# A change to a kernel

A Trainium2 kernel in raw Bass. Each change is traced through the code before it is run; then its result is given, and at the end why.

## The inputs

From the reference program:

~~~python
D_MODEL = 2048
BATCH = 1
SEQ = 512
DEPTH = 1
DEC_BATCH = 8
DEC_SEQ = 8
PAST_LEN = 2048
PAGE_SIZE = 128
D_CONV = D_MODEL // 2
CONV_GROUPS = 8
CONV_W = 31
HEAD_DIM = 128
N_HEADS = (D_MODEL // 2) // HEAD_DIM
N_KV_HEADS = 2
D_ATTN = N_HEADS * HEAD_DIM
D_MIX = D_CONV + D_ATTN
KV_W = N_KV_HEADS * HEAD_DIM
N_IDX_HEADS = 16
IDX_DIM = 64
TOPK_MAX = 256
Q_BLOCK = 128
ROPE_THETA = 10000.0
D_FF = 5632
FFN_CONV_W = 3
EPS = 1e-6
IN_SIZES = [D_CONV, D_CONV, D_ATTN, KV_W, KV_W, N_IDX_HEADS * IDX_DIM, IDX_DIM, N_IDX_HEADS]
IN_SPLITS = [sum(IN_SIZES[:i + 1]) for i in range(len(IN_SIZES) - 1)]
N_IN = sum(IN_SIZES)
kernel_name = 'hymba_conformer_dsa_convffn_step'
_drawn_inputs = setup_inputs
def setup_inputs(seed: int = 0) -> dict:
    key = jax.random.key(seed)
    ks = jax.random.split(key, 32)
    f32 = jnp.float32
    nrm = lambda k, shp, s: jax.random.normal(k, shp, f32) * s
    n_pages = PAST_LEN // PAGE_SIZE
    n_used = DEC_BATCH * n_pages
    n_pool = n_used + max(1, n_used // 4)
    page_table = jax.random.permutation(ks[0], n_pool)[:n_used].reshape(DEC_BATCH, n_pages).astype(jnp.int32)
    D = D_MODEL
    return {
        'x_prompt': nrm(ks[1], (BATCH, SEQ, D), 1.0),
        'x_sample': nrm(ks[2], (DEC_BATCH, DEC_SEQ, D), 1.0),
        'cache_k': nrm(ks[3], (DEPTH, n_pool, PAGE_SIZE, N_KV_HEADS, HEAD_DIM), 1.0),
        'cache_v': nrm(ks[4], (DEPTH, n_pool, PAGE_SIZE, N_KV_HEADS, HEAD_DIM), 1.0),
        'cache_kidx': nrm(ks[5], (DEPTH, n_pool, PAGE_SIZE, IDX_DIM), 1.0),
        'state_conv': nrm(ks[6], (DEPTH, DEC_BATCH, CONV_W - 1, D_CONV), 0.5),
        'state_ffn': nrm(ks[7], (DEPTH, DEC_BATCH, FFN_CONV_W - 1, 2 * D_FF), 1.0),
        'page_table': page_table,
        'c_prompt': nrm(ks[8], (BATCH, D), 1.0),
        'c_sample': nrm(ks[9], (DEC_BATCH, D), 1.0),
        'norm1': 1.0 + nrm(ks[10], (DEPTH, D), 0.02),
        'w_ada': nrm(ks[11], (DEPTH, D, 6 * D), 0.5 * D ** -0.5),
        'b_ada': nrm(ks[12], (DEPTH, 6 * D), 0.02),
        'w_in': nrm(ks[13], (DEPTH, D, N_IN), D ** -0.5),
        'g_q': 1.0 + nrm(ks[14], (DEPTH, HEAD_DIM), 0.02),
        'g_k': 1.0 + nrm(ks[15], (DEPTH, HEAD_DIM), 0.02),
        'w_dw_a': nrm(ks[16], (DEPTH, CONV_W, D_CONV), CONV_W ** -0.5),
        'b_dw_a': nrm(ks[17], (DEPTH, D_CONV), 0.02),
        'gn_g': 1.0 + nrm(ks[18], (DEPTH, D_CONV), 0.02),
        'gn_b': nrm(ks[19], (DEPTH, D_CONV), 0.02),
        'g_o': 1.0 + nrm(ks[20], (DEPTH, HEAD_DIM), 0.02),
        'w_out': nrm(ks[21], (DEPTH, D_MIX, D), D_MIX ** -0.5),
        'norm2': 1.0 + nrm(ks[22], (DEPTH, D), 0.02),
        'w_up': nrm(ks[23], (DEPTH, D, 2 * D_FF), D ** -0.5),
        'w_dw_f': nrm(ks[24], (DEPTH, FFN_CONV_W, 2 * D_FF), FFN_CONV_W ** -0.5),
        'b_dw_f': nrm(ks[25], (DEPTH, 2 * D_FF), 0.02),
        'w_down': nrm(ks[26], (DEPTH, D_FF, D), D_FF ** -0.5),
    }
def setup_inputs(seed=0):
    import zlib
    import numpy as np
    out = dict(_drawn_inputs(seed))
    spreads = {}
    factors = {'g_q': 8.0,
     'g_k': 2.809,
     'b_dw_a': 8.0,
     'gn_g': 38.73,
     'gn_b': 37.044,
     'g_o': 27.162,
     'norm2': 7.809,
     'b_dw_f': 8.0}
    for name, (base, spread) in spreads.items():
        noise = np.random.default_rng([zlib.crc32(name.encode()), seed]).standard_normal(out[name].shape)
        drawn = base * np.exp(spread * noise) if base else spread * noise
        out[name] = __import__('jax').numpy.asarray(drawn.astype(out[name].dtype))
    for name, factor in factors.items():
        out[name] = (out[name] * factor).astype(out[name].dtype)
    return out
~~~

## The kernel

This version passes the check below. Parts that the changes do not touch are left out, as marked.

~~~python
import numpy as np
import concourse.bass as bass
from concourse import mybir
from contextlib import ExitStack
F32 = mybir.dt.float32
F32R = mybir.dt.float32r
BF16 = mybir.dt.bfloat16
I32 = mybir.dt.int32
ACT = mybir.ActivationFunctionType
ALU = mybir.AluOpType
AX = mybir.AxisListType
D, SEQ, DB, DS = 2048, 512, 8, 8
NS = DB * DS
T = SEQ + NS
TH = T // 2
KT = D // 128
PAGES, PG = 16, 128
PAST = PAGES * PG
POOL = 160
HD, NH, NKV = 128, 8, 2
NIH, IDXD = 16, 64
DFF = 5632
FT = DFF // 128
CW = 31
NC = 9
# ... lines 26 to 28 left out
NEW = PAST + DS
PADK = PAST + NS
K_PROMPT, K_DEC = 128, 256
# ... lines 32 to 38 stand in the diff
U_QKV = U_MIX + 8 * 12
U_ADB = U_QKV + 12 * 2
U_OUT = U_ADB + 8 * 8
U_FFN = U_OUT + 16 * 2
ADA1, ADA2, ADA3 = 64, 64, 64
def const_table():
    cols, parts, at = {}, [], 0
# ... lines 46 to 52 left out
    def rot(d, n):
        r = np.zeros((n, n), np.float32)
        for m in range(n):
            lo = m % d < d // 2
# ... lines 57 to 70 left out
    scale = IDXD ** -0.5 * NIH ** -0.5
# ... lines 72 to 97 left out
class Tally:
    def __init__(self, base, i=0, per=0):
        self.base, self.i, self.per = base, i, per
        self.whole = ADA1 if base < U_QKV else ADA1 + ADA2 if base < U_ADB else ADA1 + ADA2 + ADA3
        self.whole_per = 8 if U_MIX <= base < U_QKV else 0
    def slot(self, k, n):
        assert self.per % n == 0
        return (self.base + k) % n
    def turn(self, k, n):
        return (self.base + k) // n + self.i * (self.per // n)
    def index(self, k):
        return self.base - self.whole + k + self.i * (self.per - self.whole_per)
class Chain:
    def __init__(self, eng, sem):
        self.eng, self.sem, self.n, self.sym, self.held = eng, sem, 0, 0, 0
# ... lines 113 to 118 left out
    def hold(self, ins):
        self.raise_(ins)
        self.held = self.n
    def catch(self):
        self.eng.wait_ge(self.sem, self.held + self.sym)
    def enter(self, i, start, per):
        self.start_n, self.per = self.n, per
        self.sym = (i - start) * per
    def leave(self, turns):
        assert self.n - self.start_n == self.per, ("raises a turn", self.n - self.start_n, self.per)
        self.n = self.start_n + turns * self.per
        self.sym = 0
def layer_program(nc, x_prompt, x_sample, cache_k, cache_v, cache_kidx, state_conv, state_ffn, page_table,
# ... lines 132 to 134 left out
    V, A, G = nc.vector, nc.scalar, nc.gpsimd
    mm, tr = nc.tensor.matmul, nc.tensor.transpose
    ctx = ExitStack()
    with ctx:
        def sb(name, shape, dt=F32):
            return ctx.enter_context(nc.sbuf_tensor(name, shape, dt))
        def at(offset, name, shape, dt=F32):
            with ExitStack() as inner:
                if offset:
                    inner.enter_context(nc.sbuf_tensor(f"below_{name}", [128, offset // 4], F32))
                return inner.enter_context(nc.sbuf_tensor(name, shape, dt))
        def sem(name):
            return ctx.enter_context(nc.semaphore(name))
        ident_t = sb("ident", [128, 128])
        ident = ident_t[:, :]
# ... lines 150 to 154 left out
        vT = sb("vT", [128, 8, 128])
# ... lines 156 to 163 left out
        tmp = sb("tmp", [128, 2, T])
        sq = sb("sq", [128, 2, T])
# ... lines 166 to 172 stand in the diff
        b8 = sb("b8", [NS, 8])
        small = sb("small", [128, 8, 8])
        ptab = sb("ptab", [1, DB * PAGES], I32)
        Osb = tmp[:, :, :].rearrange("p a b -> p (a b)")[:, 0:1024]
        TB = T * 4
        XB = KT * TB
        XH = at(0, "XH", [128, KT, T], F32R)
        XL = at(XB, "XL", [128, KT, T], F32R)
        o_c = 2 * XB
        n_small = cols["small"][1]
        cst = at(o_c, "cst", [128, n_small])
        o_tab = o_c + -(-n_small * 4 // 32) * 32
# ... lines 185 to 188 left out
        o_w = -(-(o_sc + 6144 + NEW * 4) // 32) * 32
# ... lines 190 to 193 left out
        xT = at(o_w, "xT", [128, KT, T])
# ... lines 195 to 222 left out
        PTd = at(o_tab + PADK * 4, "PTd", [128, PAGES + 1, NS])
        Pm = at(65536, "Pm", [128, 2, 512])
# ... lines 225 to 239 stand in the diff
        def pair(n, rows=128):
            return ps_all[0:rows, n:n + 2, 0:TH]
# ... lines 242 to 245 left out
        def cc(name, rows=128):
# ... lines 247 to 250 left out
        B_DWA, GN_G, GN_B, G_Q, G_K, G_O = 32, 40, 48, 56, 57, 58
# ... lines 252 to 257 left out
        s_hi, s_lo, s_used, s_au = sem("s_hi"), sem("s_lo"), sem("s_used"), sem("s_au")
# ... lines 259 to 263 left out
        s_sq, s_ssq, s_sqr = sem("s_sq"), sem("s_ssq"), sem("s_sqr")
        s_adr, s_adt, s_ade = sem("s_adr"), sem("s_adt"), sem("s_ade")
        s_ht, s_hh, s_X = sem("s_ht"), sem("s_hh"), sem("s_X")
# ... lines 267 to 287 left out
        s_dq, s_dy = sem("s_dq"), sem("s_dy")
        s_dos, s_dosq = sem("s_dos"), sem("s_dosq")
        s_x2 = [sem(f"s_xb{n}") for n in range(2)]
        s_x2t, s_x2e = sem("s_x2t"), sem("s_x2e")
# ... lines 292 to 302 stand in the diff
        def rows(ap, tiles):
            return ap.rearrange("(k p) n -> p k n", k=tiles)
# ... lines 305 to 322 left out
        def _(sp):
            def taken(n):
                sp.wait_ge(s_lo, n + 1)
            def multiplied(n):
                sp.wait_ge(s_au, n + 1)
            def weight(u, k, src, width):
                sp.dma_start(raw[:, u.slot(k, 4), :].rearrange("p (k n) -> p k n", n=width), src)\
                    .then_inc(s_raw[u.slot(k, 4)], 16)
            def chunk(u, k, mat, col, width=128, before=None):
                for h in range(2):
                    if before:
                        before(h)
                    else:
                        taken(u.index(k + h) - 4)
                    s = u.slot(k + h, 4)
                    sp.dma_start(raw[:, s, 0:8 * width].rearrange("p (k n) -> p k n", n=width),
                                 rows(mat[h * 1024:h * 1024 + 1024, bass.ds(col, width)], 8)).then_inc(s_raw[s], 16)
# ... lines 340 to 416 left out
            sp.wait_ge(s_doe, DB)
            for n in range(5):
                w(sp, s_x2t, 4 * (n - 1))
                src = x_prompt[0, n * 128:n * 128 + 128, :] if n < 4 else x_sample.rearrange("b t d -> (b t) d")
                sp.dma_start(xN2[0:128 if n < 4 else NS, n % 2, :], src).then_inc(s_x2[n % 2], 16)
            for c in range(2):
                chunk(Tally(U_OUT), 2 * c, wout, 128 * c, before=lambda h: multiplied(ADA1 + ADA2 + ADA3 - 4 + 2 * c + h))
# ... lines 424 to 486 stand in the diff
            G.memset(csT[:, :, NC:], 0.0).then_inc(s_ready, 1)
            def lo(u, k, n, width=1024):
                for m in range(k, k + n):
                    pool.wait_ge(s_hi, u.index(m) + 1)
                    G.tensor_tensor(wlo[:, u.slot(m, 2), 0:width], raw[:, u.slot(m, 4), 0:width],
                                    whi[:, u.slot(m, 2), 0:width].bitcast(F32), ALU.subtract).then_inc(s_lo, 1)
# ... lines 493 to 499 left out
            with pool.Fori(0, 8) as i:
                lo(Tally(U_MIX, i, 12), 0, 4)
                pool.wait_ge(s_ae, i + 1)
                pool.dma_start(nconv_s[0, :, 22:30, bass.ds(i * 128, 128)], cvs[:, 0, :]).then_inc(s_ao, 16)
                pool.dma_start(nconv_p[0, 0, :, bass.ds(i * 128, 128)], cvs[0:30, 1, :]).then_inc(s_ao, 16)
            with pool.Fori(0, 6) as i:
                lo(Tally(U_QKV, i, 4), 0, 4)
            pool.wait_ge(s_used, Tally(U_OUT).index(0) + 2)
            for b in range(DB):
                w(pool, s_dv, b - 1)
# ... lines 510 to 519 stand in the diff
            a = cols["ident"][0]
            act.dma_start(ident, consts[:, a:a + 128]).then_inc(s_cst, 16)
# ... lines 522 to 535 left out
            for n in range(5):
                src = x_prompt[0, n * 128:n * 128 + 128, :] if n < 4 else x_sample.rearrange("b t d -> (b t) d")
# ... lines 538 to 545 left out
            def hi(u, k, n=1, width=1024):
                for m in range(k, k + n):
                    act.wait_ge(s_raw[u.slot(m, 4)], (u.turn(m, 4) + 1) * 16)
                    act.wait_ge(s_used, u.index(m) + 1)
                    A.activation(whi[:, u.slot(m, 2), 0:width], raw[:, u.slot(m, 4), 0:width], ACT.Copy)\
                        .then_inc(s_hi, 1)
# ... lines 552 to 655 left out
            for u in range(34):
# ... lines 657 to 664 left out
                S = (u // 8 + 1) * 128
# ... lines 666 to 681 left out
            act.wait_ge(s_doe, DB)
            for k in range(KT):
                src = convT[:, k, :] if k < 8 else qT[:, k - 8, :]
                A.activation(XH[:, k, :], src, ACT.Copy).then_inc(s_mh, 1)
            hi(Tally(U_OUT), 0, 4)
# ... lines 687 to 755 stand in the diff
            def unit(u, m, dst, k0, first, last, width=128, kts=8, nn=0, stride=None, opH=None, opL=None, inc=True,
                     operand_from=None):
                stride = stride or width
                s = u.slot(m, 2)
                for k in range(kts):
                    if operand_from is not None:
                        pe.wait_ge(s_X, operand_from + k0 + k + 1)
# ... lines 763 to 774 left out
            def gemm(u, k, slot, rows_=128, operand_from=None):
                for m in range(2):
                    pe.wait_ge(s_lo, u.index(k + m) + 1)
                    unit(u, k + m, pair(2 * slot, rows_), m * 8, m == 0, m == 1, width=rows_, opH=XHt, opL=XLt,
                         operand_from=operand_from)
# ... lines 780 to 1076 left out
            def d_logits(b):
                pe.wait_ge(s_kte, 8 * b + 8)
                for ch in range(5):
                    S = 512 if ch < 4 else NS
# ... lines 1081 to 1140 left out
            def sum_x1(k, slot):
                pe.wait_ge(s_sq, k + (KT + 1))
                for t in range(2):
                    ins = mm(bank(6 + t, 128, 0, TH), ones[:, :], sq[:, slot, t * TH:t * TH + TH],
                             start=isinstance(k, int) and k == 0, stop=isinstance(k, int) and k == KT - 1)
                ins.then_inc(s_ssq, 1)
# ... lines 1147 to 1219 stand in the diff
            dve.wait_ge(s_cst, 48)
            V.tensor_copy(identB[:, :], ident)
# ... lines 1222 to 1226 left out
            for n, r in enumerate([59, 96, 88, 128, 120, 88, 88, 88]):
                if n % 4 == 0:
                    dve.wait_ge(s_vTt, n // 4 + 1)
                last = V.tensor_copy(vT[:, n, 0:r], bank(7 if n < 4 else 6, 128, n % 4 * 128, n % 4 * 128 + r))
                if n % 4 == 3:
                    last.then_inc(s_vTe, 1)
# ... lines 1233 to 1243 stand in the diff
            def modulation(norm, sc):
                link(STT(modA[:, :, :], adaT[:, sc:sc + KT, :], 1.0, norm().unsqueeze(2).to_broadcast([128, KT, NC]),
                         ALU.add, ALU.mult))
            def operand(n0, sh, scaled):
                at0 = n0 * 2 * KT
                for k in range(KT + 1):
                    if scaled and k % 4 == 0 and k < KT:
# ... lines 1251 to 1257 stand in the diff
                        TS(t[:, 0:SEQ], src[:, 0:SEQ], modA[:, k, 0:1], adaT[:, sh + k, 0:1], ALU.mult, ALU.add)
                        link(TT(by8(t[:, SEQ:T]), by8(src[:, SEQ:T]), modA[:, k, 1:].unsqueeze(2).to_broadcast([128, DB, DS]),
# ... lines 1260 to 1269 left out
            for k in range(KT):
                last = TT(xT[:, k, :], xT[:, k, :], rstd[:, :], ALU.mult)
# ... lines 1272 to 1321 left out
            for n in range(48):
                j, h = n // 16, n % 16
                S = (j + 2) * 128
# ... lines 1325 to 1487 left out
            for s in range(32 + 4):
# ... lines 1489 to 1492 left out
                if 0 <= s - 1 < 32:
                    u = s - 1
                    S = (u // 8 + 1) * 128
# ... lines 1496 to 1550 left out
            for k in range(KT):
                src = convT[:, k, :] if k < 8 else qT[:, k - 8, :]
                dve.wait_ge(s_mh, k + 1)
# ... lines 1554 to 1566 stand in the diff
                link.catch()
                TT(row[:, SEQ:T], row[:, SEQ:T], yS[:, :], ALU.add).then_inc(s_out, 1)
                dve.wait_ge(s_out, done)
            with dve.Fori(0, 8) as i:
                link.enter(i, 0, 2)
                for c in range(2):
                    dve.wait_ge(s_used, Tally(U_OUT, i, 4).index(2 * c + 1) + 3)
                    residual(2 * i + c, c, 32, 2 * i + (c + 1), s_x1)
                link.leave(8)
            dve.wait_ge(s_x1, 16)
            modulation(n2, 64)
            dve.wait_ge(s_sqr, 12)
            link(V.reciprocal(rstd[:, :], rstd[:, :]))
# ... lines 1580 to 1658 stand in the diff
_OUTS = [(1, SEQ, D), (DB, DS, D), (1, 1, SEQ, NKV, HD), (1, 1, SEQ, NKV, HD), (1, 1, SEQ, IDXD), (1, 1, CW - 1, D // 2),
         (1, 1, 2, 2 * DFF), (1, DB, DS, NKV, HD), (1, DB, DS, NKV, HD), (1, DB, DS, IDXD), (1, DB, CW - 1, D // 2),
# ... lines 1661 to 1676 left out
~~~

## The check

Each version is built for the chip and then run in the instruction-level simulator with its race detector on. The run must end, and the outputs must be finite and agree with the reference within bounds. A version can fail by a data race, a semaphore race, a deadlock, NaN or inf, wrong values, a read of memory that it has not written, or a refusal by the build. The simulator fills memory that was never written with NaN and refuses most reads of bytes that still belong to an earlier tile. The race detector takes semaphore waits and drains, with what follows from them, as order. Queue order serves between TensorE's matmuls and transposes, except in the row-tile case below; on another engine it does not order a compute instruction's write after an earlier compute instruction's read, whatever the distance. It also counts as data races, when nothing orders them, two engines on one PSUM bank and 32-partition quadrant, reads included; two matmuls from different row tiles of one tiling mode into one bank and quadrant; and two Pool instructions in which different Q7 cores both read or both write the same 16 partitions, the cores being counted from each operand's start partition. A wait on an engine's compute instruction covers its earlier compute instructions. Most reads of SBUF or PSUM bytes last written under another tensor's name are refused, padding included.

## Change 1, to the kernel above

~~~diff
--- before.py
+++ after.py
@@ -32,7 +32,8 @@
 OUTSIDE, TAKEN, TAKEN_LIM, BLOCKED = -1e38, -3e38, -2e38, -1e30
 SCORE_BANKS = (4, 6, 7)
 KID = 8
-NG, GT = 22, 2
+NG, GT = 11, 4
+SN_T = 11
 U_ADA = 0
 U_IDX = U_ADA + 8 * 8
 U_MIX = U_IDX + 9 * 2
@@ -166,7 +167,6 @@
         stage = sb("stage", [128, 512])
         rotG = sb("rotG", [128, 2, 128])
         yS = sb("yS", [128, NS])
-        uS = sb("uS", [128, 2, 2 * DB])
         kS = sb("kS", [NS, 128])
         dum = sb("dum", [128, 1])
         mx8 = sb("mx8", [128, 4, 8])
@@ -225,15 +225,21 @@
         PTs = at(65536 + 4096, "PTs", [128, 2, 512])
         qD = at(o_tab + PADK * 4 + 8192, "qD", [128, DB, NH, DS])
         xN2 = at(o_tab, "xN2", [128, 2, D])
-        gH = at(o_c, "gH", [128, 2, GT, T], F32R)
-        gL = at(o_c + 2 * GT * TB, "gL", [128, 2, GT, T], F32R)
-        o_f = o_w + KT * TB
+        o_x = o_w + 576
+        x1T = at(o_x, "x1T", [128, KT, T])
+        gH = at(o_c, "gH", [128, GT + 1, T], F32R)
+        gL = at(o_c + (GT + 1) * TB, "gL", [128, GT + 1, T], F32R)
+        o_f = o_x + KT * TB
         up = at(o_f, "up", [128, 2, 2 + SEQ])
         us = at(o_f + 4128, "us", [128, 2, DB, 2 + DS])
-        o_g = o_c + 4 * GT * TB
-        sN = at(o_g, "sN", [16, 2, GT * 128])
-        sF = at(o_g + 2048, "sF", [128, 2 * GT, 16])
-        fo = at(o_f + 4800, "fo", [16, 2, 2, GT * 128])
+        sF = at(o_f + 4800, "sF", [128, FT * 2, 2 * DB])
+        uS = at(o_f + 10432, "uS", [128, 2, 2 * GT, 2 * DB])
+        uP = at(o_f + 11456, "uP", [128, 2, 2 * GT, 2])
+        foS = at(o_f + 11584, "foS", [128, 2, 128])
+        foP = at(o_f + 12608, "foP", [4 * GT, 2, 128])
+        sN = at(o_tab, "sN", [128, SN_T * 128])
+        yst = [tmp[:, 0, 0:512], tmp[:, 1, 0:512], sq[:, 0, 0:512], sq[:, 1, 0:512]]
+        yss = stage[0:NS, :].rearrange("p (a c) -> p a c", c=128)
         ps_all = ctx.enter_context(nc.psum_tensor("ps", [128, 8, 512], F32))
         def bank(n, rows=128, c0=0, c1=512):
             return ps_all[0:rows, n, c0:c1]
@@ -292,11 +298,16 @@
         s_mh = sem("s_mh")
         s_x1 = sem("s_x1")
         s_sn, s_snt, s_sne = sem("s_sn"), sem("s_snt"), sem("s_sne")
-        s_g1, s_gl, s_gt, s_g, s_gh = sem("s_g1"), sem("s_gl"), sem("s_gt"), sem("s_g"), sem("s_gh")
-        s_uv, s_fot, s_foe, s_foo = sem("s_uv"), sem("s_fot"), sem("s_foe"), sem("s_foo")
-        s_yt, s_ye, s_yo = sem("s_yt"), sem("s_ye"), [sem("s_yo0"), sem("s_yo1")]
+        s_gl, s_gt, s_g, s_gh = sem("s_gl"), sem("s_gt"), sem("s_g"), sem("s_gh")
+        s_uv, s_t0, s_c3 = sem("s_uv"), sem("s_t0"), sem("s_c3")
+        s_fot, s_foe, s_foo = sem("s_fot"), sem("s_foe"), [sem("s_foo0"), sem("s_foo1")]
+        s_yt, s_ye, s_yo = sem("s_yt"), sem("s_ye"), [sem(f"s_yo{n}") for n in range(4)]
         s_end = sem("s_end")
         block = ctx.enter_context(nc.Block())
+        def slot_of(par, j):
+            return j if j else GT * par
+        def by8(ap):
+            return ap.rearrange("p (b t) -> p b t", t=DS)
         def w(eng, s, v):
             if not isinstance(v, int) or v > 0:
                 eng.wait_ge(s, v)
@@ -424,63 +435,52 @@
             with sp.Fori(1, 8) as i:
                 for c in range(2):
                     chunk(Tally(U_OUT, i, 4), 2 * c, wout, i * 256 + 128 * c)
-            def up_units(u, k, g, q):
-                j, v = q // 2, q % 2
-                chunk(u, k, wup, g * (GT * 128) + (v * DFF + j * 128))
-            def state_load(g):
-                w(sp, s_snt, g)
+            def up_units(u, k, g, j):
                 for v in range(2):
-                    sp.dma_start(sN[:, v, :], state_ffn[0].rearrange("b r c -> (b r) c")
-                                 [:, bass.ds(g * (GT * 128) + v * DFF, GT * 128)]).then_inc(s_sn, 16)
-            def rows_ready(g):
-                sp.wait_ge(s_foe, 2 * g + 2)
-            def down_unit(u, k, g, m, rows_of=None):
+                    chunk(u, k + 2 * v, wup, g * (GT * 128) + (v * DFF + j * 128))
+            def down_unit(u, k, g, m):
                 taken(u.index(k) - 4)
-                if rows_of is not None:
-                    rows_ready(rows_of)
-                weight(u, k, rows(wdn[bass.ds(g * (GT * 128), GT * 128), m * 512:m * 512 + 512], GT), 512)
-            def ffn_out(g):
+                weight(u, k, rows(wdn[bass.ds(g * (GT * 128), GT * 128), m * 256:m * 256 + 256], GT), 256)
+            def ffn_out(g, par):
+                sp.wait_ge(s_foe, g + 1)
                 for v in range(2):
                     cs = bass.ds(g * (GT * 128) + v * DFF, GT * 128)
-                    sp.dma_start(nffn_p[0, 0, :, cs], fo[0:2, 0, v, :]).then_inc(s_foo, 16)
-                    sp.dma_start(nffn_s[0].rearrange("b r c -> (b r) c")[:, cs], fo[:, 1, v, :]).then_inc(s_foo, 16)
-            for q in range(2):
-                up_units(Tally(U_FFN), 2 * q, 0, q)
-            sp.wait_ge(s_x1, KT)
-            state_load(0)
-            for q in range(2, 4):
-                up_units(Tally(U_FFN), 2 * q, 0, q)
-            def group(u, g):
-                state_load(g)
-                for q in range(4):
-                    up_units(u, 3 * q, g, q)
-                    down_unit(u, 3 * q + 2, g - 1, q, rows_of=g - 1 if q == 1 else None)
-                    if q == 1:
-                        ffn_out(g - 1)
-            with sp.Fori(0, 10) as r:
-                group(Tally(U_FFN + 8, r, 24), 2 * r + 1)
-                group(Tally(U_FFN + 20, r, 24), 2 * r + 2)
-            group(Tally(U_FFN + 8 + 240), 21)
-            for m in range(4):
-                down_unit(Tally(U_FFN + 8 + 252), m, 21, m)
-            rows_ready(21)
-            ffn_out(21)
-            for n in range(20):
-                tt, q = n // 4, n % 4
+                    sp.dma_start(nffn_s[0].rearrange("b r c -> (b r) c")[:, cs].rearrange("r (j c) -> j r c", c=128),
+                                 foS[64 * v:64 * v + 64, par, :]).then_inc(s_foo[par], 16)
+                    sp.dma_start(nffn_p[0, 0, :, cs].rearrange("r (j c) -> j r c", c=128),
+                                 foP[8 * v:8 * v + 8, par, :]).then_inc(s_foo[par], 16)
+            for h in range(8):
+                sp.dma_start(sN[16 * h:16 * h + 16, :], state_ffn[0].rearrange("b r c -> (b r) c")
+                             [:, h * SN_T * 128:(h + 1) * SN_T * 128]).then_inc(s_sn, 16)
+            for j in range(GT):
+                up_units(Tally(U_FFN), 4 * j, 0, j)
+            def group(u, g, par):
+                up_units(u, 0, g + 1, 0)
+                for m in range(8):
+                    down_unit(u, 4 + m, g, m)
+                ffn_out(g, par)
+                for j in range(1, GT):
+                    up_units(u, 8 + 4 * j, g + 1, j)
+            with sp.Fori(0, 5) as r:
+                group(Tally(U_FFN + 16, r, 48), 2 * r, 0)
+                group(Tally(U_FFN + 40, r, 48), 2 * r + 1, 1)
+            for m in range(8):
+                down_unit(Tally(U_FFN + 256), m, 10, m)
+            ffn_out(10, 0)
+            for n in range(KT):
                 sp.wait_ge(s_ye, n + 1)
-                if tt < 4:
-                    sp.dma_start(y_p[0, tt * 128:tt * 128 + 128, q * 512:q * 512 + 512], tmp[:, n % 2, 0:512])\
-                        .then_inc(s_yo[n % 2], 16)
-                else:
-                    sp.dma_start(y_s.rearrange("b t d -> (b t) d")[:, q * 512:q * 512 + 512], tmp[0:NS, n % 2, 0:512])\
-                        .then_inc(s_yo[n % 2], 16)
+                cs = slice(n * 128, n * 128 + 128)
+                sp.dma_start(y_p[0, :, cs].rearrange("(t p) c -> p t c", p=128),
+                             yst[n % 4].rearrange("p (t c) -> p t c", c=128)).then_inc(s_yo[n % 4], 16)
+                sp.dma_start(y_s.rearrange("b t d -> (b t) d")[:, cs], yss[:, n % 4, :]).then_inc(s_yo[n % 4], 16)
             sp.wait_ge(s_end, 16)
             sp.wait_ge(s_kio, 32)
             sp.wait_ge(s_ao, 8 * 32)
             sp.wait_ge(s_vo, 4 * 32)
-            sp.wait_ge(s_foo, NG * 64)
-            for n in range(2):
-                sp.wait_ge(s_yo[n], 160)
+            sp.wait_ge(s_foo[0], 6 * 64)
+            sp.wait_ge(s_foo[1], 5 * 64)
+            for n in range(4):
+                sp.wait_ge(s_yo[n], 4 * 32)
         @block.gpsimd
         def _(pool):
             G.memset(ones[:, :], 1.0).then_inc(s_ready, 1)
@@ -510,10 +510,10 @@
                 pages_of(pool, lambda k: Vp[:, b % 2, k, :], cache_v, b, 0, PAGES, s_vp[b % 2])
             with pool.Fori(0, 8) as i:
                 lo(Tally(U_OUT, i, 4), 0, 4)
-            lo(Tally(U_FFN), 0, 8)
-            with pool.Fori(0, 21) as i:
-                lo(Tally(U_FFN + 8, i, 12), 0, 12)
-            lo(Tally(U_FFN + 8 + 252), 0, 4)
+            with pool.Fori(0, 2) as i:
+                lo(Tally(U_FFN, i, 8), 0, 8)
+            with pool.Fori(0, 31) as i:
+                lo(Tally(U_FFN + 16, i, 8), 0, 8)
         @block.scalar
         def _(act):
             act.dma_start(cst[:, :], consts[:, 0:n_small]).then_inc(s_cst, 16)
@@ -687,69 +687,121 @@
             def square_x1(k, slot):
                 act.wait_ge(s_x1, k + 1)
                 act.wait_ge(s_ssq, k + (KT - 1))
-                A.activation(sq[:, slot, :], xT[:, bass.ds(k, 1), :].rearrange("p a t -> p (a t)"), ACT.Square).then_inc(s_sq, 1)
+                A.activation(sq[:, slot, :], x1T[:, bass.ds(k, 1), :].rearrange("p a t -> p (a t)"), ACT.Square).then_inc(s_sq, 1)
             with act.Fori(1, 8) as i:
                 for c in range(2):
                     hi(Tally(U_OUT, i, 4), 2 * c, 2)
                     square_x1(2 * i + (c - 2), c)
+            for half in range(2):
+                act.wait_ge(s_snt, half + 1)
+                if half == 0:
+                    A.activation(sF[:, :, :].rearrange("p (h i) r -> p i h r", i=SN_T)[:, 0:8],
+                                 ps_all[:, 4:6, :].rearrange("p a (i h r) -> p (a i) h r", h=8, r=16), ACT.Copy).then_inc(s_sne, 1)
+                else:
+                    A.activation(sF[:, :, :].rearrange("p (h i) r -> p i h r", i=SN_T)[:, 8:11],
+                                 bank(4, 128, 0, 384).rearrange("p (i h r) -> p i h r", h=8, r=16), ACT.Copy).then_inc(s_sne, 1)
             square_x1(KT - 2, 0)
             square_x1(KT - 1, 1)
             act.wait_ge(s_ssq, 2 * KT)
             A.activation(halves(rstd[:, :]), pair(6), ACT.Sqrt, bias=eps[:, 0:1], scale=1.0 / D).then_inc(s_sqr, 1)
             hi(Tally(U_FFN), 0, 2)
             operand_hi(1)
-            def fo_rows(g, j):
-                act.wait_ge(s_fot, 2 * g + j + 1)
-                if j == 0:
-                    w(act, s_foo, 64 * g)
-                for v in range(2):
-                    A.activation(fo[0:2, 0, v, j * 128:j * 128 + 128], bank(5, 2, v * 256, v * 256 + 128), ACT.Copy)
-                    last = A.activation(fo[0:16, 1, v, j * 128:j * 128 + 128], bank(5, 16, v * 256 + 128, v * 256 + 256),
-                                        ACT.Copy)
-                last.then_inc(s_foe, 1)
+            def up_evac(u, k, g, j, v):
+                e = 8 * g + 2 * j + v
+                ch = g * GT + (j + v * FT)
+                act.wait_ge(s_used, u.index(k) + 3)
+                w(act, s_c3, e - 1)
+                s_ = by8(bank(2 * v + 1, 128, SEQ - TH, TH))
+                A.activation(up[:, v, 2:2 + TH], bank(2 * v, 128, 0, TH), ACT.Copy)
+                A.activation(up[:, v, 2 + TH:], bank(2 * v + 1, 128, 0, SEQ - TH), ACT.Copy)
+                A.activation(us[:, v, :, 2:], s_, ACT.Copy)
+                A.activation(us[:, v, :, 0:2], sF[:, bass.ds(ch, 1), :].rearrange("p a (b r) -> p (a b) r", r=2), ACT.Copy)\
+                    .then_inc(s_uv, 1)
+                act.wait_ge(s_uv, e + 1)
+                if v == 1:
+                    w(act, s_gt, 4 * g + j)
+                bias, tap = vT[:, 2, bass.ds(ch, 1)], vT[:, 5, bass.ds(ch, 1)]
+                A.activation(tmp[:, v, 0:SEQ], up[:, v, 0:SEQ], ACT.Identity, bias=bias, scale=tap)
+                A.activation(by8(tmp[:, v, SEQ:T]), us[:, v, :, 0:DS], ACT.Identity, bias=bias, scale=tap).then_inc(s_t0, 1)
             def silu_gate(g, j):
-                act.wait_ge(s_g1, 2 * g + j + 1)
+                e = 8 * g + 2 * j
+                act.wait_ge(s_c3, e + 1)
+                w(act, s_gh, 4 * g + j)
                 A.activation(sq[:, 0, :], tmp[:, 0, :], ACT.Silu).then_inc(s_gl, 1)
-            def g_hi(g, j, par):
-                act.wait_ge(s_gt, 2 * g + j + 1)
-                A.activation(gH[:, par, j, :], sq[:, 1, :], ACT.Copy).then_inc(s_gh, 1)
-            def group_end(g, par):
-                fo_rows(g, 1)
-                g_hi(g, 1, par)
-            def group(u, g, par, down=True):
-                n = 3 if down else 2
-                if down:
-                    hi(u, 0, 2)
-                    group_end(g - 1, 1 - par)
-                    hi(u, 2, 1)
-                hi(u, n, 2)
-                silu_gate(g, 0)
-                if down:
-                    hi(u, 5, 1)
-                hi(u, 2 * n, 2)
-                fo_rows(g, 0)
-                g_hi(g, 0, par)
-                if down:
-                    hi(u, 8, 1)
-                hi(u, 3 * n, 2)
-                silu_gate(g, 1)
-                if down:
-                    hi(u, 11, 1)
-            group(Tally(U_FFN), 0, 0, down=False)
-            with act.Fori(0, 10) as r:
-                group(Tally(U_FFN + 8, r, 24), 2 * r + 1, 1)
-                group(Tally(U_FFN + 20, r, 24), 2 * r + 2, 0)
-            group(Tally(U_FFN + 8 + 240), 21, 1)
-            hi(Tally(U_FFN + 8 + 252), 0, 2)
-            group_end(21, 1)
-            hi(Tally(U_FFN + 8 + 252), 2, 2)
-            for n in range(20):
-                if n % 2:
-                    act.wait_ge(s_yt, n + 1)
-                    w(act, s_yo[1], 16 * (n // 2))
-                    act.wait_ge(s_ye, n)
-                    r_ = 128 if n < 16 else NS
-                    A.activation(tmp[0:r_, 1, 0:512], bank(4 + n % 4, r_), ACT.Copy).then_inc(s_ye, 1)
+            def g_hi(g, j, slot):
+                act.wait_ge(s_gt, 4 * g + j + 1)
+                A.activation(gH[:, slot, :], sq[:, 1, :], ACT.Copy).then_inc(s_gh, 1)
+            def fo_rows(g, par):
+                act.wait_ge(s_fot, g + 1)
+                w(act, s_foo[par], (g - par) * 32)
+                A.activation(foS[:, par, :], bank(5, 128, 0, 128), ACT.Copy)
+                A.activation(foP[:, par, :], bank(5, 16, 128, 256), ACT.Copy).then_inc(s_foe, 1)
+            def up_pair(u, k, g, j, first=False):
+                hi(u, k + 1)
+                hi(u, k + 2)
+                hi(u, k + 3)
+                up_evac(u, k + 1, g, j, 0)
+                hi(u, k + 4)
+                silu_gate(g, j)
+            u = Tally(U_FFN)
+            for j in range(GT):
+                if j:
+                    hi(u, 4 * j + 1)
+                    up_evac(u, 4 * j - 1, 0, j - 1, 1)
+                    hi(u, 4 * j + 2)
+                    g_hi(0, j - 1, slot_of(0, j - 1))
+                else:
+                    hi(u, 2)
+                hi(u, 4 * j + 3)
+                up_evac(u, 4 * j + 1, 0, j, 0)
+                hi(u, 4 * j + 4)
+                silu_gate(0, j)
+            def group(u, g, par):
+                before = Tally(u.base - 24, u.i, u.per) if u.base > U_FFN + 16 else None
+                for j in range(GT):
+                    k = 8 + 4 * j if j else 0
+                    at_ = k - 1 if j != 1 else 3
+                    hi(u, k + 1)
+                    if j != 1:
+                        up_evac(u, k - 1, g if j == 0 else g + 1, GT - 1 if j == 0 else j - 1, 1)
+                    hi(u, k + 2)
+                    if j != 1:
+                        g_hi(g if j == 0 else g + 1, GT - 1 if j == 0 else j - 1, slot_of(par if j == 0 else 1 - par, GT - 1 if j == 0 else j - 1))
+                    hi(u, k + 3)
+                    up_evac(u, k + 1, g + 1, j, 0)
+                    hi(u, k + 4)
+                    silu_gate(g + 1, j)
+                    if j == 0:
+                        hi(u, 5)
+                        up_evac(u, 3, g + 1, 0, 1)
+                        hi(u, 6)
+                        g_hi(g + 1, 0, slot_of(1 - par, 0))
+                        for m in range(7, 10):
+                            hi(u, m)
+                        fo_rows(g, par)
+                        for m in range(10, 13):
+                            hi(u, m)
+            with act.Fori(0, 5) as r:
+                group(Tally(U_FFN + 16, r, 48), 2 * r, 0)
+                group(Tally(U_FFN + 40, r, 48), 2 * r + 1, 1)
+            u = Tally(U_FFN + 256)
+            hi(u, 1)
+            up_evac(u, -1, 10, 3, 1)
+            g_hi(10, 3, 3)
+            def y_rows(n):
+                act.wait_ge(s_yt, n + 1)
+                w(act, s_yo[n % 4], 32 * (n // 4))
+                A.activation(yst[n % 4], bank(n % 2), ACT.Copy)
+                A.activation(yss[:, n % 4, :], bank(4, NS, n % 4 * 128, n % 4 * 128 + 128), ACT.Copy).then_inc(s_ye, 1)
+            for m in range(2, 8):
+                hi(u, m)
+                if m == 4:
+                    fo_rows(10, 0)
+                if m >= 4:
+                    y_rows(2 * m - 8)
+                    y_rows(2 * m - 7)
+            for n in range(8, KT):
+                y_rows(n)
         @block.tensor
         def _(pe):
             pe.sem_inc(s_used, 2)
@@ -1147,73 +1199,77 @@
             out_turn(1)
             with pe.Fori(2, 8) as i:
                 out_turn(i)
+            pe.wait_ge(s_sn, 128)
+            for i in range(SN_T):
+                if i == 8:
+                    pe.wait_ge(s_sne, 1)
+                ins = tr(bank(4 + i % 8 // 4, 128, i % 4 * 128, i % 4 * 128 + 128), sN[:, i * 128:i * 128 + 128], ident)
+                if i in (7, SN_T - 1):
+                    ins.then_inc(s_snt, 1)
             sum_x1(KT - 2, 0)
             sum_x1(KT - 1, 1)
-            def state_rows(g, j):
-                pe.wait_ge(s_uv, 4 * g + 2 * j + 2)
-                w(pe, s_foe, 2 * g + j)
-                for v in range(2):
-                    tr(bank(5, 2, v * 256, v * 256 + 128), up[:, v, SEQ:], ident)
-                    ins = tr(bank(5, 16, v * 256 + 128, v * 256 + 256), uS[:, v, :], ident)
-                ins.then_inc(s_fot, 1)
-            def down(u, k, g, par, m, tail=False):
-                gh = lambda kk, t: gH[:, par, kk, t * TH:t * TH + TH]
-                gl = lambda kk, t: gL[:, par, kk, t * TH:t * TH + TH]
+            def state_rows(g, par):
+                pe.wait_ge(s_c3, 8 * g + 8)
+                w(pe, s_foe, g)
+                tr(bank(5, 128, 0, 128), uS[:, par, :, :].rearrange("p q r -> p (q r)"), ident)
+                tr(bank(5, 4 * GT, 128, 256), uP[:, par, :, :].rearrange("p q r -> p (q r)"), ident).then_inc(s_fot, 1)
+            def up_gemm(u, k, g, j, v, operand_from=None):
+                e = 8 * g + 2 * j + v
+                w(pe, s_uv, e - 1)
+                gemm(u, k, v, operand_from=operand_from)
+            def down(u, k, g, par, m):
+                gh = lambda kk, t: gH[:, slot_of(par, kk), t * TH:t * TH + TH]
+                gl = lambda kk, t: gL[:, slot_of(par, kk), t * TH:t * TH + TH]
                 pe.wait_ge(s_lo, u.index(k) + 1)
-                for nn in range(4):
-                    n = 4 * m + nn
-                    if nn == 0 and not tail:
-                        pe.wait_ge(s_uv, 4 * (g + 1) + m)
-                    else:
-                        pe.wait_ge(s_dy, 16 * g + (n + 1))
-                    ins = unit(u, k, pair(6 if nn % 2 else 2 * (1 - m % 2)), 0, True, True, width=128, kts=GT, nn=nn,
-                               stride=512, opH=gh, opL=gl, inc=(nn == 3))
-                    if nn < 3:
+                for nn in range(2):
+                    n = 2 * m + nn
+                    pe.wait_ge(s_dy, 16 * g + n + 1)
+                    ins = unit(u, k, pair(2 if nn else 6), 0, True, True, width=128, kts=GT, nn=nn,
+                               stride=256, opH=gh, opL=gl, inc=(nn == 1))
+                    if nn == 0:
                         ins.then_inc(s_dq, 1)
-            def group(u, g, par, with_down=True):
-                pe.wait_ge(s_sn, 32 * (g + 1))
-                w(pe, s_sne, g)
-                for j in range(GT):
-                    for v in range(2):
-                        ins = mm(bank(4, 128, (2 * j + v) * 16, (2 * j + v) * 16 + 16), sN[:, v, j * 128:j * 128 + 128],
-                                 ident[0:16, 0:16], start=True, stop=True)
-                ins.then_inc(s_snt, 1)
-                for q in range(4):
-                    if with_down:
-                        pe.wait_ge(s_dy, 16 * g + (4 * q - 15))
-                        if q == 0:
-                            pe.wait_ge(s_uv, 4 * g - 1)
-                        gemm(u, 3 * q, q % 2)
-                        if q == 0:
-                            pe.wait_ge(s_g, 2 * g)
-                        down(u, 3 * q + 2, g - 1, 1 - par, q)
-                    else:
-                        w(pe, s_uv, q - 1)
-                        gemm(u, 2 * q, q % 2, operand_from=2 * KT if q == 0 else None)
-                    if q % 2:
-                        state_rows(g, q // 2)
-            group(Tally(U_FFN), 0, 0, False)
-            with pe.Fori(0, 10) as r:
-                group(Tally(U_FFN + 8, r, 24), 2 * r + 1, 1)
-                group(Tally(U_FFN + 20, r, 24), 2 * r + 2, 0)
-            group(Tally(U_FFN + 248), 21, 1)
+            def group(u, g, par):
+                up_gemm(u, 0, g + 1, 0, 0)
+                up_gemm(u, 2, g + 1, 0, 1)
+                pe.wait_ge(s_g, 4 * g + 4)
+                for m in range(8):
+                    if m == 1:
+                        pe.wait_ge(s_uv, 8 * g + 10)
+                    down(u, 4 + m, g, par, m)
+                    if m == 3:
+                        state_rows(g, par)
+                for j in range(1, GT):
+                    if j == 1:
+                        pe.wait_ge(s_dy, 16 * g + 18)
+                    up_gemm(u, 8 + 4 * j, g + 1, j, 0)
+                    up_gemm(u, 10 + 4 * j, g + 1, j, 1)
+            for j in range(GT):
+                up_gemm(Tally(U_FFN), 4 * j, 0, j, 0, operand_from=2 * KT if j == 0 else None)
+                up_gemm(Tally(U_FFN), 4 * j + 2, 0, j, 1)
+            with pe.Fori(0, 5) as r:
+                group(Tally(U_FFN + 16, r, 48), 2 * r, 0)
+                group(Tally(U_FFN + 40, r, 48), 2 * r + 1, 1)
+            def y_tr(n):
+                pe.wait_ge(s_dy, 16 * 10 + n + 3)
+                w(pe, s_ye, n - 1)
+                for t in range(4):
+                    tr(bank(n % 2, 128, t * 128, t * 128 + 128), x1T[:, n, t * 128:t * 128 + 128], ident)
+                tr(bank(4, NS, n % 4 * 128, n % 4 * 128 + 128), x1T[:, n, SEQ:T], ident).then_inc(s_yt, 1)
+            pe.wait_ge(s_uv, 88)
             pe.wait_ge(s_g, 44)
-            for m in range(4):
-                down(Tally(U_FFN + 260), m, 21, 1, m, True)
-            pe.wait_ge(s_dy, NG * KT + 2)
-            pe.wait_ge(s_foe, 2 * NG)
-            for n in range(20):
-                tt, q = n // 4, n % 4
-                r = 128 if tt < 4 else NS
-                w(pe, s_ye, n - 3)
-                for j in range(4):
-                    ins = tr(bank(4 + n % 4, r, j * 128, j * 128 + 128), xT[:, 4 * q + j, tt * 128:tt * 128 + r], ident)
-                ins.then_inc(s_yt, 1)
+            for m in range(8):
+                down(Tally(U_FFN + 256), m, 10, 0, m)
+                if m == 1:
+                    state_rows(10, 0)
+                if m >= 1:
+                    y_tr(2 * m - 2)
+                    y_tr(2 * m - 1)
+            y_tr(14)
+            y_tr(15)
         @block.vector
         def _(dve):
             link = Chain(dve, s_dve)
             TT, TS, STT = V.tensor_tensor, V.tensor_scalar, V.scalar_tensor_tensor
-            by8 = lambda ap: ap.rearrange("p (b t) -> p b t", t=DS)
             dve.sem_inc(s_dy, 2)
             V.memset(eps[:, 0:1], EPS).then_inc(s_ready, 1)
             V.memset(eps[:, 1:2], HD * EPS).then_inc(s_ready, 1)
@@ -1233,11 +1289,11 @@
             dve.wait_ge(s_vTe, 2)
             TS(rotG[:, 0, :], cc("rot128"), v0(G_Q), None, ALU.mult)
             TS(rotG[:, 1, :], cc("rot128"), v0(G_K), None, ALU.mult)
-            def x_in(n, bk, s_in, s_out):
+            def x_in(n, bk, s_in, s_out, to=xT):
                 tt, q = n // 4, n % 4
                 r = 128 if tt < 4 else NS
                 dve.wait_ge(s_in, n + 1)
-                V.tensor_copy(xT[:, 4 * q:4 * q + 4, tt * 128:tt * 128 + r],
+                V.tensor_copy(to[:, 4 * q:4 * q + 4, tt * 128:tt * 128 + r],
                               bank(bk).rearrange("p (j t) -> p j t", j=4)[:, :, 0:r]).then_inc(s_out, 1)
             for n in range(20):
                 x_in(n, n % 4, s_xt, s_xe)
@@ -1251,7 +1307,7 @@
                         dve.wait_ge(s_ade, 5 + k // 4)
                     if k < KT:
                         t = tmp[:, k % 2, :]
-                        src = xT[:, k, :]
+                        src = xT[:, k, :] if scaled else x1T[:, k, :]
                         if not scaled:
                             link(TT(t, src, rstd[:, :], ALU.mult))
                             src = t
@@ -1554,13 +1610,13 @@
                 TT(XL[:, k, :], src, XH[:, k, :].bitcast(F32), ALU.subtract).then_inc(s_X, 1)
             dve.wait_ge(s_X, 2 * KT)
             for n in range(20):
-                x_in(n, 4 + n % 4, s_x2t, s_x2e)
+                x_in(n, 4 + n % 4, s_x2t, s_x2e, x1T)
             dve.wait_ge(s_x2e, 20)
             def residual(n, slot, gate, done, s_out):
                 a, b_ = bank(2 * slot, 128, 0, TH), bank(2 * slot + 1, 128, 0, SEQ - TH)
                 gp = adaT[:, bass.ds(n + gate, 1), 0:1].rearrange("p a c -> p (a c)")
                 gs = adaT[:, bass.ds(n + gate, 1), 1:NC].rearrange("p a c -> p (a c)").unsqueeze(2).to_broadcast([128, DB, DS])
-                row = xT[:, bass.ds(n, 1), :].rearrange("p a t -> p (a t)")
+                row = x1T[:, bass.ds(n, 1), :].rearrange("p a t -> p (a t)")
                 link.hold(TT(by8(yS[:, :]), by8(bank(2 * slot + 1, 128, SEQ - TH, TH)), gs, ALU.mult))
                 STT(row[:, 0:TH], a, gp, row[:, 0:TH], ALU.mult, ALU.add)
                 STT(row[:, TH:SEQ], b_, gp, row[:, TH:SEQ], ALU.mult, ALU.add)
@@ -1580,79 +1636,70 @@
             operand(1, 48, False)
             V.memset(up[:, :, 0:2], 0.0)
             dve.wait_ge(s_x2e, 20)
-            def conv3(g, j, v):
+            def conv3(g, j, v, par):
+                e = 8 * g + 2 * j + v
                 ch = g * GT + (j + v * FT)
-                bias = vT[:, 2, bass.ds(ch, 1)]
                 tap = lambda k: vT[:, 5 + k, bass.ds(ch, 1)]
                 pa, sa = tmp[:, v, 0:SEQ], by8(tmp[:, v, SEQ:T])
-                link.hold(TS(pa, up[:, v, 0:SEQ], tap(0), bias, ALU.mult, ALU.add))
-                link(TS(sa, us[:, v, :, 0:DS], tap(0), bias, ALU.mult, ALU.add))
+                dve.wait_ge(s_t0, e + 1)
+                if j == 0 and v == 0:
+                    w(dve, s_fot, g - 1)
                 link.hold(STT(pa, up[:, v, 1:1 + SEQ], tap(1), pa, ALU.mult, ALU.add))
                 link(STT(sa, us[:, v, :, 1:1 + DS], tap(1), sa, ALU.mult, ALU.add))
-                link.hold(STT(pa, up[:, v, 2:2 + SEQ], tap(2), pa, ALU.mult, ALU.add))
-                last = STT(sa, us[:, v, :, 2:2 + DS], tap(2), sa, ALU.mult, ALU.add)
-                if v == 0:
-                    last.then_inc(s_g1, 1)
+                V.tensor_copy(uS[:, par, v * GT + j, :].rearrange("p (b r) -> p b r", r=2), us[:, v, :, DS:])
+                V.tensor_copy(uP[:, par, v * GT + j, :], up[:, v, SEQ:])
+                STT(pa, up[:, v, 2:2 + SEQ], tap(2), pa, ALU.mult, ALU.add)
+                STT(sa, us[:, v, :, 2:2 + DS], tap(2), sa, ALU.mult, ALU.add).then_inc(s_c3, 1)
+                if v == 1:
+                    dve.wait_ge(s_c3, e + 1)
+            def gate(g, j):
+                dve.wait_ge(s_gl, 4 * g + j + 1)
+                TT(sq[:, 1, :], sq[:, 0, :], tmp[:, 1, :], ALU.mult).then_inc(s_gt, 1)
+            def gate_lo(g, j, slot):
+                dve.wait_ge(s_gh, 4 * g + j + 1)
+                TT(gL[:, slot, :], sq[:, 1, :], gH[:, slot, :].bitcast(F32), ALU.subtract).then_inc(s_g, 1)
+            def pair_turn(g, j, par):
+                conv3(g, j, 0, par)
+                conv3(g, j, 1, par)
+                gate(g, j)
+                gate_lo(g, j, slot_of(par, j))
+            def down_out(u, k, g, n):
+                if n % 2 == 0:
+                    dve.wait_ge(s_dq, 8 * g + (n // 2 + 1))
                 else:
-                    link(last)
-            def up_out(done, g, j, v):
-                q = 2 * j + v
-                dve.wait_ge(s_used, done + 3)
-                w(dve, s_fot, 2 * g + j)
-                V.tensor_copy(up[:, v, 2:2 + TH], bank(2 * v, 128, 0, TH))
-                V.tensor_copy(up[:, v, 2 + TH:], bank(2 * v + 1, 128, 0, SEQ - TH))
-                V.tensor_copy(us[:, v, :, 0:2], sF[:, q, :].rearrange("p (b r) -> p b r", r=2))
-                s_ = by8(bank(2 * v + 1, 128, SEQ - TH, TH))
-                V.tensor_copy(uS[:, v, :].rearrange("p (b r) -> p b r", r=2), s_[:, :, DS - 2:])
-                V.tensor_copy(us[:, v, :, 2:], s_).then_inc(s_uv, 1)
-                dve.wait_ge(s_uv, 4 * g + q + 1)
-            def gate(g, j, par):
-                dve.wait_ge(s_gl, 2 * g + j + 1)
-                TT(sq[:, 1, :], sq[:, 0, :], tmp[:, 1, :], ALU.mult).then_inc(s_gt, 1)
-                dve.wait_ge(s_gh, 2 * g + j + 1)
-                TT(gL[:, par, j, :], sq[:, 1, :], gH[:, par, j, :].bitcast(F32), ALU.subtract).then_inc(s_g, 1)
-            def group_end(g, par):
-                conv3(g, 1, 1)
-                gate(g, 1, par)
-            def group(u, g, par, with_down=True):
-                if with_down:
-                    group_end(g - 1, 1 - par)
-                dve.wait_ge(s_snt, g + 1)
-                V.tensor_copy(sF[:, :, :], bank(4, 128, 0, 2 * GT * 16).rearrange("p (q r) -> p q r", r=16)).then_inc(s_sne, 1)
-                dve.wait_ge(s_sne, g + 1)
-                for q in range(4):
-                    j, v = q // 2, q % 2
-                    up_out(u.index((3 if with_down else 2) * q + 1), g, j, v)
-                    if with_down:
-                        down_out(u, 3 * q + 2, g - 1, q)
-                    if q < 3:
-                        conv3(g, j, v)
-                    if q == 1:
-                        gate(g, 0, par)
-            def down_out(u, k, g, m):
-                for nn in range(4):
-                    n = 4 * m + nn
-                    if nn < 3:
-                        dve.wait_ge(s_dq, 12 * g + (3 * m + nn + 1))
-                    else:
-                        dve.wait_ge(s_used, u.index(k) + 3)
-                    residual(n, 3 if nn % 2 else 1 - m % 2, 80, 16 * g + (n + 3), s_dy)
-            group(Tally(U_FFN), 0, 0, False)
-            with dve.Fori(0, 10) as r:
-                link.enter(r, 0, 76)
-                group(Tally(U_FFN + 8, r, 24), 2 * r + 1, 1)
-                group(Tally(U_FFN + 20, r, 24), 2 * r + 2, 0)
-                link.leave(10)
-            group(Tally(U_FFN + 248), 21, 1)
-            group_end(21, 1)
-            for m in range(4):
-                down_out(Tally(U_FFN + 260), m, 21, m)
-            for n in range(0, 20, 2):
-                dve.wait_ge(s_yt, n + 1)
-                w(dve, s_yo[0], 16 * (n // 2))
-                w(dve, s_ye, n)
-                r_ = 128 if n < 16 else NS
-                V.tensor_copy(tmp[0:r_, 0, 0:512], bank(4 + n % 4, r_)).then_inc(s_ye, 1)
+                    dve.wait_ge(s_used, u.index(k + n // 2) + 3)
+                residual(n, 1 if n % 2 else 3, 80, 16 * g + (n + 3), s_dy)
+            for j in range(GT):
+                if j < GT - 1:
+                    pair_turn(0, j, 0)
+                else:
+                    conv3(0, j, 0, 0)
+            def group(u, g, par):
+                conv3(g, GT - 1, 1, par)
+                gate(g, GT - 1)
+                gate_lo(g, GT - 1, GT - 1)
+                conv3(g + 1, 0, 0, 1 - par)
+                down_out(u, 4, g, 0)
+                conv3(g + 1, 0, 1, 1 - par)
+                down_out(u, 4, g, 1)
+                gate(g + 1, 0)
+                down_out(u, 4, g, 2)
+                gate_lo(g + 1, 0, slot_of(1 - par, 0))
+                for n in range(3, 16):
+                    down_out(u, 4, g, n)
+                pair_turn(g + 1, 1, 1 - par)
+                pair_turn(g + 1, 2, 1 - par)
+                conv3(g + 1, 3, 0, 1 - par)
+            with dve.Fori(0, 5) as r:
+                link.enter(r, 0, 64)
+                group(Tally(U_FFN + 16, r, 48), 2 * r, 0)
+                group(Tally(U_FFN + 40, r, 48), 2 * r + 1, 1)
+                link.leave(5)
+            conv3(10, 3, 1, 0)
+            gate(10, 3)
+            gate_lo(10, 3, 3)
+            for n in range(16):
+                down_out(Tally(U_FFN + 256), 0, 10, n)
 _INS = ['x_prompt', 'x_sample', 'cache_k', 'cache_v', 'cache_kidx', 'state_conv', 'state_ffn', 'page_table',
         'c_prompt', 'c_sample', 'norm1', 'w_ada', 'b_ada', 'w_in', 'g_q', 'g_k', 'w_dw_a', 'b_dw_a', 'gn_g', 'gn_b',
         'g_o', 'w_out', 'norm2', 'w_up', 'w_dw_f', 'b_dw_f', 'w_down']
~~~

### Trace

1. Diff in order.
 - Constants: GT becomes 4, NG 11, SN_T 11.
 - Allocation: uS leaves the persistent area. x1T is placed at o_w+576. gH and gL get 5 slots. sF, uS, uP, foS, foP and sN are new or moved.
 - Semaphores: s_g1 goes. s_t0, s_c3, two s_foo and four s_yo come.
 - SP: one sN load, 24-unit groups, 256-wide down weights, per-group ffn_out, column outputs.
 - Pool: lo in eights.
 - ACT: sF evacuation, up_evac (banks 0-3), silu, g_hi, fo_rows, y_rows.
 - PE: sN transposes (banks 4, 5), up_gemm on pair(0)/pair(2), down on pair(6)/pair(2), state_rows (bank 5), y_tr (banks 0, 1, 4).
 - DVE: x_in and residual go to x1T. conv3 loses tap 0. gate, down_out and the group order change.

2. Unit counts. Group 0 has 4 j times 4 = 16 units. Each of 10 groups has 4+8+12 = 24, and the tail has 8, so 264 in all. Pool makes 2*8 + 31*8 = 264. ACT makes 0,1, then 2..16 in the prologue, where 16 is unit 0 of the next group; each group makes 1..24, and the tail makes 1..7. The order has no gap. `down_unit` loads 4 rows of 256 = 1024 elements, which fills a raw slot. This closes.

3. Chain count. conv3 raises 2 and residual 1. A group has 8 conv3 and 16 residuals, so 32, and two groups make 64, as `link.enter(r, 0, 64)` says.

4. Layout. sF is 88*16*4 = 5632 bytes, 4800 to 10432; uS 1024 to 11456; uP 128 to 11584; foS 1024 to 12608; foP 1024. They abut without overlap. gH plus gL end at o_c+23040; whether o_x lies at or above that depends on o_w, whose terms are left out. The total is also not formable.

5. sN and sF. Eight loads of 16 partitions give s_sn 128, and all 128 partitions are written before `pe.wait_ge(s_sn, 128)`. Transposes 0..7 fill banks 4 and 5. Transpose 8 waits for s_sne 1, so bank 4 is free again. ACT later reads sF, which it wrote itself. Is that ordered? PE's s_sq wait on the later square covers the sF copies, and ACT then has `act.wait_ge(s_ssq, 2 * KT)`. Closed.

6. up_evac by hand, e = 0: s_used covers unit 1, up[:,0] is written, s_uv = 1, ACT waits for 1, and tap 0 raises s_t0 to 1. For e = 2, `w(act, s_c3, e - 1)` asks for 1, so conv3 of e = 0 has left up[:,0]. Is tmp[:,0], which ACT itself reads in silu, rewritten unordered? ACT first runs g_hi(0,0), waiting for s_gt 1, and DVE's gate waited for s_gl 1, so the silu read is complete. For v = 1, `w(act, s_gt, 4 * g + j)` protects tmp[:,1] from the previous gate. Both close.

7. gH/gL slots. Slot 0 is used by even groups, 4 by odd ones, and 1..3 are shared. g_hi(g+1,1) follows hi(u,18), which needs unit 16, so PE has finished downs 4..11. gate_lo(g+1,1) follows down_out 15. The parity slot was last read in group g-1. PE's wait `s_g >= 4 * g + 4` covers gL, and through s_gh, gH. Closed.

8. PSUM banks 0-3 in the up stage. up_gemm(g,j,v) at e waits for `s_uv >= e - 1`, which is the evacuation of e-2, the previous owner of the same pair. For e = 9 this is 8, the evacuation of e = 7. Closed for up against up.

9. Down against up on banks 2 and 3, with r = 0, g = 0. PE runs up_gemm(u,0,1,0,0) into banks 0, 1, then up_gemm(u,2,1,0,1), e = 9, into pair(2) = banks 2, 3. It waits for s_g 4 and enters the m loop. In `if m == 1: pe.wait_ge(s_uv, 8 * g + 10)` the value 10 is exactly the evacuation of e = 9. At m = 0 it is not executed.
 For m = 0, nn = 0: s_dy >= 1, and the output is pair(6). For m = 0, nn = 1: s_dy >= 2, and `pair(2 if nn else 6)` gives banks 2, 3. `dve.sem_inc(s_dy, 2)` already supplies 2. So the first down unit writes banks 2, 3, still holding the e = 9 result unless something else has waited for ACT.

10. Is there an indirect order? `pe.wait_ge(s_lo, u.index(4) + 1)` needs Pool's lo of unit 4, hence ACT's hi(4). ACT's order is hi(4), silu_gate(1,0), hi(5), then `up_evac(u, 3, g + 1, 0, 1)`. The evacuation comes after hi(4) and hi(5). s_g 4 comes from gate_lo(0,3), which DVE issues before conv3(1,0,0), so it says nothing of e = 9. The s_dy value predates both. No path leads from up_evac's reads of banks 2, 3 to the second down product.
 The opposite direction is open too: up_evac waits for s_used of unit 3, which PE raises before unit 4, and for s_c3 >= 8. Neither waits for a down product.

11. Middle trip, g = 5: up_gemm e = 49 fills banks 2, 3. At m = 0, nn = 1 the wait is s_dy >= 82, and 80 residuals plus 2 give 82 once group 4 is through. The wait s_uv >= 50 comes only at m = 1. The gap repeats. In the last loop group, g = 9, s_dy >= 146 is likewise met after 144 residuals. The tail has `pe.wait_ge(s_uv, 88)` ahead of m = 0, so it is guarded.

12. Consequence. A TensorE write and a ScalarE read meet on the same bank and quadrants. The Trainium skill's PSUM page gives the rule to semaphore-guard PSUM by bank and quadrant, and says that the hardware does not arbitrate. ACT also has silu_gate (waiting on DVE's conv3) and hi(5) ahead of the evacuation, while PE has only the four-row product of nn = 0, so the write is likely to come first as well. The v = 1 activations would then be lost.

13. Would progress stop anywhere? DVE does conv3(g+1,0,0), down_out 0, conv3(g+1,0,1), down_out 1. down_out 0 needs s_dq from nn = 0 of unit 4, which needs nothing later from DVE. conv3(g+1,0,1) needs s_t0 from up_evac(3), which needs s_c3 8g+8 and unit 3. ACT's silu_gate needs s_c3 8g+9, already raised. No cycle appears.

14. State rows and output. state_rows(g) waits for s_c3 8g+8 and s_foe g. uS is rewritten only after `w(dve, s_fot, g - 1)`, right for two parities. s_foo: even groups number 6 and odd 5, each adding 64, matching the final waits; `(g - par) * 32` is 64 per earlier same-parity group. y_tr(n) waits for residual n through 160+n+3 and for s_ye n-1, which frees bank n%2. Its bank 4 columns rotate by four, but PE's write for n beside ACT's read for n-1 in bank 4 is guarded only by `s_ye >= n - 1`, so the n-1 copy may still be running. That is a second conflict, on one bank and the same quadrants, later in the run.

15. Weighing. The first fault is met in the first FFN loop group: banks 2, 3 are written by down m = 0, nn = 1 with no order against up_evac of e = 9. It is absent from the ordering graph on every schedule. The bank 4 overlap in the output tail comes later. Wrong values could follow from the first, but the detector is expected to name the race before any comparison. The forecast is a data race in PSUM.

Verdict before the run: it fails with a data race (chance of passing: 4 in 100).

### Result

The version failed with a data race.

~~~text
RaceCondition: Single-core race (core 0)
READ(up) without proper synchronization with prior op WRITE(up) which is DVE instruction #1616, but this READ is only synchronized with DVE instructions through #1615.
Prior Instruction I-20733 : DVE Memset wait:S[s_X]>=48 out=[dt.float32@up_set:[[1028, 128], [514, 2], [1, 2]]] mode=Const constant=0 
Current Instruction I-8027 : ACT Activation wait:S[s_uv]>=1 out=[dt.float32@tmp_set:[[1152, 128], [1, 512]]] in=[dt.float32@up_set:[[1028, 128], [1, 512]], dt.float32@vT_set+256:[[1024, 128], [1, 1]], dt.float32@vT_set+640:[[1024, 128], [1, 1]], 0] func=ActivationFunctionType.Identity 
~~~

## Trying a fix

The read is ACT's Identity activation in `up_evac`, after `s_uv` 1: tap 0 reads `up[:, 0, 0:SEQ]`, columns 0 and 1 included. DVE #1616 is `V.memset(up[:, :, 0:2], 0.0)`, which raises nothing. ACT is ordered only through #1615, likely the end of `operand`, by `s_X`, PE and `s_used`. The change set this off by moving tap 0 from DVE to ACT. The zeros must precede a counted DVE write; placed before `operand`, existing waits cover them without a new semaphore. The same slip, a handover without a covering wait, stands in steps 9 and 14: the wait for `s_uv` must precede m = 0, and `y_tr` must wait for `s_ye` n. As `y_rows(0)` follows `hi(u, 4)`, which needs unit 2, `y_tr` must start at m = 2.

~~~diff
--- before.py
+++ after.py
@@ -1233,7 +1233,6 @@
                 up_gemm(u, 2, g + 1, 0, 1)
                 pe.wait_ge(s_g, 4 * g + 4)
+                pe.wait_ge(s_uv, 8 * g + 10)
                 for m in range(8):
-                    if m == 1:
-                        pe.wait_ge(s_uv, 8 * g + 10)
                     down(u, 4 + m, g, par, m)
                     if m == 3:
@@ -1252,5 +1251,5 @@
             def y_tr(n):
                 pe.wait_ge(s_dy, 16 * 10 + n + 3)
-                w(pe, s_ye, n - 1)
+                w(pe, s_ye, n)
                 for t in range(4):
                     tr(bank(n % 2, 128, t * 128, t * 128 + 128), x1T[:, n, t * 128:t * 128 + 128], ident)
@@ -1262,9 +1261,9 @@
                 if m == 1:
                     state_rows(10, 0)
-                if m >= 1:
-                    y_tr(2 * m - 2)
-                    y_tr(2 * m - 1)
-            y_tr(14)
-            y_tr(15)
+                if m >= 2:
+                    y_tr(2 * m - 4)
+                    y_tr(2 * m - 3)
+            for n in range(12, KT):
+                y_tr(n)
         @block.vector
         def _(dve):
@@ -1634,6 +1633,6 @@
             dve.wait_ge(s_sqr, 12)
             link(V.reciprocal(rstd[:, :], rstd[:, :]))
+            V.memset(up[:, :, 0:2], 0.0)
             operand(1, 48, False)
-            V.memset(up[:, :, 0:2], 0.0)
             dve.wait_ge(s_x2e, 20)
             def conv3(g, j, v, par):
~~~

The memset now precedes the DVE writes that ACT already waits for through PE. The evacuation of e = 8g + 9 needs unit 3 and `hi(5)`, neither a down product, so the earlier wait closes no cycle. In the tail, for m = 2 to 5, `y_tr(2m - 3)` needs `y_rows(2m - 4)`, which follows `hi(m + 2)` and thus unit m, already done; for m = 6 and 7 that `y_rows` follows `hi(7)` and thus unit 5, already done too. Risks are an unseen earlier owner of the memset's bytes, the layout above `gL`, and a further race in the long FFN section. Chance of passing: 77 in 100.

The patched version passed the check.

The run confirms the reordered memset as a cure; the patched version was not run on a chip. No hunk was run alone. The lines of `operand` that raise `s_X` are left out, so the cover of the moved memset rests on the message, its wait for `s_X` 48 and the bound #1615, and on the run. "must precede m = 0" is too strong: `nn = 0` writes `pair(6)`, so only `nn = 1` needs that wait, and this overlap is given up. "`y_tr` must start at m = 2" is too: `y_tr(0)` may stay at m = 1, as `y_tr(1)` is the first call held by `s_ye`.

## Why change 1 failed

The checker's rule decides: between engines, order comes from waits and drains, with what follows from them. The Trainium skill's overview also says that engines synchronize only through semaphores, so the hazard is real on a chip; whether it bites is unclear, since the memset is short and may well land first. Before the change DVE did the evacuation and tap 0 itself, and `dve.wait_ge(s_uv, 4 * g + q + 1)` covered the earlier memset.

The trace in hindsight. The outcome was reached by a wrong cause: steps 9 to 12 and 15 blame banks 2 and 3, while the message names `up`.

Step 6, "up[:,0] is written, s_uv = 1": ACT writes columns 2 to 513 only; columns 0 and 1 come from the DVE memset.

Step 15, "The first fault is met in the first FFN loop group": it is met at e = 0, in the prologue before the loop.

The result leaves steps 9 to 11 and 14 untested. By the code both gaps are real. The patched version lacks them: `pe.wait_ge(s_uv, 8 * g + 10)` now stands before the m loop, and `y_tr(n)` waits for `s_ye` n.

Step 4 rightly left its `o_w` bound open, since the terms are left out; step 12's "likely" order was a guess.

To carry over. When a read moves to another engine, list every writer of each column it covers, one-time border memsets included, and find the order for each, such as a semaphore raised by that write or, for a compute write, by a later compute instruction of its engine or on or after an explicit drain of that engine, on which the new reader waits directly or through other engines, as ACT does here on `s_X` through PE and `s_used`.
